# Retention value projection rewritten as a seven-product Strassen–Winograd scheme, with SBUF tags regrouped to make room

A Trainium2 kernel in Tile, reviewed for correctness before it was run.

## The reference

~~~python
import jax, jax.numpy as jnp
from jax import lax
import numpy as np
D_MODEL = 1024
BATCH = 1
SEQ = 512
DEPTH = 1
CHUNK = 64
Q_BLOCK = 128
SB_HEADS = 8
SB_HEAD_DIM = D_MODEL // SB_HEADS
SB_WIDTH = SB_HEADS * SB_HEAD_DIM
RET_HEADS = 4
RET_KEY_DIM = D_MODEL // RET_HEADS
RET_VAL_DIM = D_MODEL // RET_HEADS
RET_QK_WIDTH = RET_HEADS * RET_KEY_DIM
RET_WIDTH = RET_HEADS * RET_VAL_DIM
ROPE_BASE = 10000.0
EPS = 1e-6
SPLIT_SIZES = (SB_WIDTH, SB_WIDTH, SB_WIDTH, SB_WIDTH,
               RET_QK_WIDTH, RET_QK_WIDTH, RET_WIDTH, RET_WIDTH,
               D_MODEL, D_MODEL)
IN_COLS = sum(SPLIT_SIZES)
SPLIT_POINTS = tuple(int(v) for v in np.cumsum(SPLIT_SIZES)[:-1])
kernel_name = "hybrid_stickbreak_retention_gated_block"
def rms_norm(x, gain):
    xf = x.astype(jnp.float32)
    y = xf * lax.rsqrt(jnp.mean(xf * xf, axis=-1, keepdims=True) + EPS)
    return (y * gain.astype(jnp.float32)).astype(x.dtype)
def split_heads(t, n_heads):
    b, s, w = t.shape
    return t.reshape(b, s, n_heads, w // n_heads).transpose(0, 2, 1, 3)
def merge_heads(t):
    b, h, s, d = t.shape
    return t.transpose(0, 2, 1, 3).reshape(b, s, h * d)
def rotary(t):
    s, d = t.shape[2], t.shape[3]
    inv_freq = ROPE_BASE ** (-jnp.arange(0, d, 2, dtype=jnp.float32) / d)
    ang = jnp.arange(s, dtype=jnp.float32)[:, None] * inv_freq[None, :]
    cos, sin = jnp.cos(ang), jnp.sin(ang)
    tf = t.astype(jnp.float32)
    t1, t2 = tf[..., : d // 2], tf[..., d // 2:]
    out = jnp.concatenate([t1 * cos - t2 * sin, t1 * sin + t2 * cos], axis=-1)
    return out.astype(t.dtype)
def stick_breaking_attention(q, k, v):
    b, h, s, d = q.shape
    nb = s // Q_BLOCK
    qb = q.reshape(b, h, nb, Q_BLOCK, d).transpose(2, 0, 1, 3, 4)
    kpos = jnp.arange(s)
    scale = d ** -0.5
    def block(args):
        qi, i = args
        z = jnp.einsum('bhqd,bhkd->bhqk', qi, k).astype(jnp.float32) * scale
        qpos = i * Q_BLOCK + jnp.arange(Q_BLOCK)
        mask = kpos[None, :] < qpos[:, None]
        log_keep = jnp.where(mask, jax.nn.log_sigmoid(-z), 0.0)
        suffix = lax.cumsum(log_keep, axis=3, reverse=True) - log_keep
        w = jnp.where(mask, jnp.exp(jax.nn.log_sigmoid(z) + suffix), 0.0)
        return jnp.einsum('bhqk,bhkd->bhqd', w.astype(v.dtype), v)
    out = lax.map(block, (qb, jnp.arange(nb)))
    return out.transpose(1, 2, 0, 3, 4).reshape(b, h, s, d)
def chunkwise_retention(q, k, v):
    dtype = v.dtype
    q, k, v = (a.astype(jnp.float32) for a in (q, k, v))
    b, h, s, dk = q.shape
    dv = v.shape[-1]
    n = s // CHUNK
    log_gamma = jnp.log1p(-jnp.exp2(-5.0 - jnp.arange(h, dtype=jnp.float32)))
    qc = q.reshape(b, h, n, CHUNK, dk)
    kc = k.reshape(b, h, n, CHUNK, dk)
    vc = v.reshape(b, h, n, CHUNK, dv)
    idx = jnp.arange(CHUNK, dtype=jnp.float32)
    intra_decay = jnp.exp(log_gamma[:, None, None] * jnp.abs(idx[:, None] - idx[None, :]))
    scores = jnp.einsum('bhnqd,bhnkd->bhnqk', qc, kc) * intra_decay[None, :, None]
    intra = jnp.einsum('bhnqk,bhnke->bhnqe', scores, vc)
    q_decay = jnp.exp(log_gamma[:, None] * (idx + 1.0))[None, :, :, None]
    k_decay = jnp.exp(log_gamma[:, None] * (CHUNK - 1.0 - idx))[None, :, :, None]
    chunk_decay = jnp.exp(log_gamma * CHUNK)[None, :, None, None]
    def step(state, inp):
        qi, ki, vi = inp
        out = jnp.einsum('bhqd,bhde->bhqe', qi * q_decay, state)
        state = state * chunk_decay + jnp.einsum('bhkd,bhke->bhde', ki * k_decay, vi)
        return state, out
    init = jnp.zeros((b, h, dk, dv), jnp.float32)
    xs = (qc.transpose(2, 0, 1, 3, 4), kc.transpose(2, 0, 1, 3, 4), vc.transpose(2, 0, 1, 3, 4))
    _, inter = lax.scan(step, init, xs)
    out = intra + inter.transpose(1, 2, 0, 3, 4)
    return out.reshape(b, h, s, dv).astype(dtype)
def setup_inputs(seed: int = 0) -> dict:
    key = jax.random.key(seed)
    ks = jax.random.split(key, 10)
    f32 = jnp.float32
    x = jax.random.normal(ks[0], (BATCH, SEQ, D_MODEL), f32)
    norm_gain = 1.0 + 0.05 * jax.random.normal(ks[1], (DEPTH, D_MODEL), f32)
    w_in = jax.random.normal(ks[2], (DEPTH, D_MODEL, IN_COLS), f32) * D_MODEL ** -0.5
    b_merge = 0.01 * jax.random.normal(ks[3], (DEPTH, 2, D_MODEL), f32)
    sb_q_gain = 1.0 + 0.05 * jax.random.normal(ks[4], (DEPTH, SB_HEAD_DIM), f32)
    sb_k_gain = 1.0 + 0.05 * jax.random.normal(ks[5], (DEPTH, SB_HEAD_DIM), f32)
    ret_out_gain = 1.0 + 0.05 * jax.random.normal(ks[6], (DEPTH, RET_HEADS, RET_VAL_DIM), f32)
    w_branch_sb = jax.random.normal(ks[7], (DEPTH, SB_WIDTH, D_MODEL), f32) * SB_WIDTH ** -0.5
    w_branch_ret = jax.random.normal(ks[8], (DEPTH, RET_WIDTH, D_MODEL), f32) * RET_WIDTH ** -0.5
    w_out = jax.random.normal(ks[9], (DEPTH, D_MODEL, D_MODEL), f32) * D_MODEL ** -0.5
    return {"x": x, "norm_gain": norm_gain, "w_in": w_in, "b_merge": b_merge,
            "sb_q_gain": sb_q_gain, "sb_k_gain": sb_k_gain, "ret_out_gain": ret_out_gain,
            "w_branch_sb": w_branch_sb, "w_branch_ret": w_branch_ret, "w_out": w_out}
def reference(x, norm_gain, w_in, b_merge, sb_q_gain, sb_k_gain, ret_out_gain,
              w_branch_sb, w_branch_ret, w_out):
    for layer in range(DEPTH):
        h = rms_norm(x, norm_gain[layer])
        proj = jnp.einsum('bsd,dc->bsc', h, w_in[layer])
        (sb_q, sb_k, sb_v, sb_g, r_q, r_k, r_v, r_g, m_sb, m_ret) = jnp.split(proj, SPLIT_POINTS, axis=-1)
        qa = rms_norm(split_heads(sb_q, SB_HEADS), sb_q_gain[layer])
        ka = rms_norm(split_heads(sb_k, SB_HEADS), sb_k_gain[layer])
        va = split_heads(sb_v, SB_HEADS)
        out_a = merge_heads(stick_breaking_attention(qa, ka, va)) * jax.nn.silu(sb_g)
        qb = rotary(split_heads(r_q, RET_HEADS))
        kb = rotary(split_heads(r_k, RET_HEADS)) * (RET_KEY_DIM ** -0.5)
        vb = split_heads(r_v, RET_HEADS)
        ret = chunkwise_retention(qb, kb, vb)
        ret = rms_norm(ret, ret_out_gain[layer][None, :, None, :])
        out_b = merge_heads(ret) * jax.nn.silu(r_g)
        p_a = jnp.einsum('bsw,wd->bsd', out_a, w_branch_sb[layer])
        p_b = jnp.einsum('bsw,wd->bsd', out_b, w_branch_ret[layer])
        merged = (jax.nn.sigmoid(m_sb + b_merge[layer, 0]) * p_a
                  + jax.nn.sigmoid(m_ret + b_merge[layer, 1]) * p_b)
        x = x + jnp.einsum('bsd,de->bse', merged, w_out[layer])
    return x
_drawn_inputs = setup_inputs
def setup_inputs(seed=0):
    import zlib
    import numpy as np
    out = dict(_drawn_inputs(seed))
    spreads = {}
    factors = {'b_merge': 8.0, 'sb_q_gain': 8.0, 'sb_k_gain': 8.0, 'ret_out_gain': 3.656}
    for name, (base, spread) in spreads.items():
        noise = np.random.default_rng([zlib.crc32(name.encode()), seed]).standard_normal(out[name].shape)
        drawn = base * np.exp(spread * noise) if base else spread * noise
        out[name] = __import__('jax').numpy.asarray(drawn.astype(out[name].dtype))
    for name, factor in factors.items():
        out[name] = (out[name] * factor).astype(out[name].dtype)
    return out
~~~

## The kernel before

This version passed the check below.

~~~python
from contextlib import ExitStack
import concourse.bass as bass
from concourse import mybir
from concourse.masks import make_identity
from concourse._compat import with_exitstack
F32 = mybir.dt.float32
F32R = mybir.dt.float32r
AF = mybir.ActivationFunctionType
ALU = mybir.AluOpType
P = 128
S = 512
D = 1024
NT = S // P
NK = D // P
SBH = 8
HD = 128
RH = 4
EPS = 1e-6
MASKED = -1e30
C_Q, C_K, C_V, C_G = 0, 1024, 2048, 3072
C_RQ, C_RK, C_RV, C_RG = 4096, 5120, 6144, 7168
C_MA, C_MB = 8192, 9216
V_NG, V_BM, V_QG, V_KG, V_RG, V_N = 0, 8, 24, 25, 26, 34
V_ROOM, M_ROOM = 66, 112
RAW_BUFS = 2
V_BUFS = 14
N_IDLE = 8
W_QK, W_Z, W_W = 8, 1, 1
W_RQ, W_RZ, W_RO, W_RN = 8, 2, 2, 5
class Interleaver:
    def __init__(self):
        self.side = []
        self.wait = 0
    def add(self, gen):
        self.side.append(gen)
    def resume(self):
        try:
            self.wait = next(self.side[0])
        except StopIteration:
            self.side.pop(0)
            self.wait = 0
    def step(self):
        self.wait -= 1
        while self.side and self.wait <= 0:
            self.resume()
    def drain(self, ready):
        while not ready():
            self.resume()
@with_exitstack
def hybrid_block(ctx, tc, x, x_t, vecs, w_in, w_a, w_b, w_o, cos_t, sin_t, decay, out):
    nc = tc.nc
    PSUM = bass.MemoryType.PSUM
    const = ctx.enter_context(tc.tile_pool(name="const", bufs=1))
    wpool = ctx.enter_context(tc.tile_pool(name="wpool", bufs=2))
    big = ctx.enter_context(tc.tile_pool(name="big", bufs=1))
    tmp = ctx.enter_context(tc.tile_pool(name="tmp", bufs=4))
    small = ctx.enter_context(tc.tile_pool(name="small", bufs=3))
    ps_mm = ctx.enter_context(tc.tile_pool(name="ps_mm", bufs=5, space=PSUM))
    ps_a = ctx.enter_context(tc.tile_pool(name="ps_a", bufs=3, space=PSUM))
    work = Interleaver()
    def f32(ap):
        return ap.bitcast(F32)
    def matmul(*a, **k):
        tc.keep_in_program_order(nc.tensor.matmul(*a, **k))
    def transpose(*a):
        tc.keep_in_program_order(nc.tensor.transpose(*a))
    def mm3(ps, a, b, first, last):
        matmul(ps, a[0], b[0], start=first, stop=False)
        matmul(ps, a[0], b[1], start=False, stop=False)
        matmul(ps, a[1], b[0], start=False, stop=last)
    def side_psum(name):
        return ps_a.tile([P, S], F32, tag="a", name=name)
    def T_tile(name, dtype=F32R):
        return big.tile([P, 4, S], dtype, tag="T", bufs=4, name=name)
    def G_tile(name):
        return big.tile([P, S], F32, tag="G", bufs=8, name=name)
    def O_pair(name):
        return [big.tile([P, S], F32R, tag="O", bufs=16, name=f"{name}_{q}") for q in range(2)]
    wT_pair = [const.tile([P, NT, S], F32R, name=f"wT_{q}") for q in range(2)]
    def tmp_tile(name):
        return tmp.tile([P, S], F32, tag="tmp", name=name)
    def split(hi, lo, src):
        nc.scalar.copy(hi, src)
        nc.vector.tensor_sub(lo, src, f32(hi))
    def load(dst, src):
        tc.keep_in_program_order(nc.sync.dma_start(dst, src))
    def load_weights(dst, w, k, n, blocks):
        rows = w[k * P : (k + n) * P, :].rearrange("(a p) c -> p a c", p=P)
        c0, width = blocks[0]
        if len(blocks) == 1:
            load(dst, rows[:, :, c0 : c0 + width])
            return
        step = blocks[1][0] - c0
        for a in range(n):
            src = rows[:, a, c0 - c0 % step : c0 - c0 % step + 2 * step].rearrange("p (b c) -> p b c", b=2)
            load(
                dst[:, a, :].rearrange("p (b c) -> p b c", b=2),
                src[:, :, c0 % step : c0 % step + width],
            )
    zero = const.tile([P, 1], F32, name="zero")
    nc.gpsimd.memset(zero, 0.0)
    warm = const.tile([P, 1], F32, name="warm")
    nc.scalar.activation(warm, zero, AF.Sigmoid)
    vec = const.tile([P, V_ROOM], F32, name="vec")[:, :V_N]
    xT_hi = const.tile([P, NK, S], F32R, name="xT_hi")
    xT_lo = const.tile([P, NK, S], F32R, name="xT_lo")
    def first_loads():
        raws = [wpool.tile([P, 2, S], F32, tag="raw", bufs=RAW_BUFS, name=f"first_raw{k}") for k in range(2)]
        xt = [T_tile(f"xt{hf}", F32) for hf in range(2)]
        for k in range(NK):
            ks = slice(k * P, (k + 1) * P)
            if k < 4:
                load_weights(raws[k // 2][:, k % 2 : k % 2 + 1, :], w_in, k, 1, ((C_Q, 256), (C_K, 256)))
            load(xt[k // 4][:, k % 4, :], x_t[ks, :])
            if k == 0:
                load(vec, vecs)
        for k in range(NK):
            r = xt[k // 4][:, k % 4, :]
            g = vec[:, V_NG + k : V_NG + k + 1]
            nc.scalar.activation(xT_hi[:, k, :], r, AF.Copy, scale=g)
            nc.vector.scalar_tensor_tensor(
                xT_lo[:, k, :], r, g, f32(xT_hi[:, k, :]), op0=ALU.mult, op1=ALU.subtract
            )
        return raws
    first = first_loads()
    idle = const.tile([P, S], mybir.dt.bfloat16, name="idle")
    nc.vector.memset(idle, 0.0)
    pi = side_psum("pi")
    for j in range(N_IDLE):
        matmul(pi, idle[:, :P], idle, start=True, stop=True)
    ident = const.tile([P, P], F32, name="ident")
    make_identity(nc, ident)
    neg_mask = const.tile([P, P], F32, name="neg_mask")
    nc.gpsimd.memset(neg_mask, 0.0)
    nc.gpsimd.affine_select(
        out=neg_mask, in_=neg_mask, pattern=[[-1, P]], base=0, channel_multiplier=1,
        compare_op=ALU.is_gt, fill=MASKED,
    )
    for t in wT_pair:
        nc.vector.tensor_copy(t[:, NT - 1, (NT - 2) * P : (NT - 1) * P], zero.broadcast_to([P, P]))
    m_half = const.tile([P, M_ROOM], F32, name="m_half")[:, :16]
    nc.gpsimd.memset(m_half, -0.5)
    def rsqrt(dst, ssq, n, width):
        t = small.tile([P, 16], F32, tag="ms", name="ms")
        nc.vector.tensor_scalar(t[:, :width], ssq, 1.0 / n, EPS, op0=ALU.mult, op1=ALU.add)
        nc.gpsimd.tensor_tensor(dst, t[:, :width], m_half[:, :width], op=ALU.pow)
    def load_split(name, w, blocks):
        for k in range(0, NK, 2):
            with tc.high_priority():
                if name == "qk0" and k < 4:
                    raw = first[k // 2]
                else:
                    raw = wpool.tile([P, 2, S], F32, tag="raw", bufs=RAW_BUFS, name=f"{name}_raw{k}")
                    load_weights(raw, w, k, 2, blocks)
                hi = wpool.tile([P, 2, S], F32R, tag="whi", name=f"{name}_hi{k}")
                lo = wpool.tile([P, 2, S], F32R, tag="wlo", name=f"{name}_lo{k}")
                if name == "qk0" and k < 4:
                    for j in range(2):
                        nc.vector.tensor_copy(hi[:, j, :], raw[:, j, :])
                        nc.vector.tensor_sub(lo[:, j, :], raw[:, j, :], f32(hi[:, j, :]))
                else:
                    split(hi, lo, raw)
            for j in range(2):
                yield k + j, hi[:, j, :], lo[:, j, :]
    def dense(name, act, w, blocks, rows):
        ps = [ps_mm.tile([P, S], F32, tag="mm", name=f"{name}_ps{j}") for j in range(4)]
        late = []
        for k, hi, lo in load_split(name, w, blocks):
            if name == "fin1" and k >= NK - 2:
                late.append((k, act(k), (hi, lo)))
                continue
            ahi, alo = act(k)
            if name == "qk0" and k < 2:
                for a, b in ((ahi, hi), (ahi, lo), (alo, hi)):
                    for j in range(4):
                        matmul(ps[j], a[:, j * P : (j + 1) * P], b, start=k == 0 and a is ahi and b is hi, stop=False)
                continue
            for j in range(4):
                js = slice(j * P, (j + 1) * P)
                if rows:
                    mm3(ps[j], (ahi[:, js], alo[:, js]), (hi, lo), k == 0, k == NK - 1)
                else:
                    mm3(ps[j], (hi[:, js], lo[:, js]), (ahi, alo), k == 0, k == NK - 1)
                if j % 2 == 1 and not (k == NK - 1 and j == 3):
                    work.step()
        for j in range(4 if late else 0):
            for k, a, b in late:
                mm3(ps[j], [t[:, j * P : (j + 1) * P] for t in a], b, False, k == NK - 1)
        return ps
    def proj(name, blocks, rows):
        return dense(name, lambda k: (xT_hi[:, k, :], xT_lo[:, k, :]), w_in, blocks, rows)
    rx = const.tile([P, NT], F32, name="rx")
    rx2 = const.tile([P, NT], F32, name="rx2")
    rb = const.tile([P, S], F32, name="rb")
    cr = const.tile([P, S], F32, name="cr")
    sr = const.tile([P, S], F32, name="sr")
    def token_norm():
        yield 9
        ssx = small.tile([P, NT], F32, tag="ssx", bufs=1, name="ssx")
        ts = []
        for hf in range(2):
            t = T_tile(f"x{hf}", F32).rearrange("p a s -> p (a s)").rearrange("p (b d) -> p b d", b=2)
            ts.append(t)
            load(t, x[2 * hf * P : (2 * hf + 2) * P, :].rearrange("(b p) d -> p b d", p=P))
        for hf, t in enumerate(ts):
            for j in range(2):
                tb = 2 * hf + j
                s2 = small.tile([P, 2], F32, tag="s2", name="s2")
                sq = tmp.tile([P, S], F32, tag="sq", bufs=1, name="sqx")
                for c in range(2):
                    nc.scalar.activation(sq, t[:, j, c * S : (c + 1) * S], AF.Square, accum_out=s2[:, c : c + 1])
                nc.vector.tensor_add(ssx[:, tb : tb + 1], s2[:, 0:1], s2[:, 1:2])
        rsqrt(rx, ssx, D, NT)
        nc.gpsimd.tensor_mul(rx2, rx, rx)
        yield 1
    def token_norm_rows():
        load(cr, cos_t)
        load(sr, sin_t)
        yield 5
        pr = side_psum("pr")
        for tb in range(NT):
            rc = tmp.tile([P, P], F32, tag="rc", bufs=2, name="rc")
            nc.vector.tensor_copy(rc, rx[:, tb : tb + 1].broadcast_to([P, P]))
            matmul(pr[:, tb * P : (tb + 1) * P], rc, ident, start=True, stop=True)
        nc.vector.tensor_copy(rb, pr)
        nc.gpsimd.tensor_mul(cr, cr, rb)
        nc.gpsimd.tensor_mul(sr, sr, rb)
        yield 1
    qk_parts = {}
    def qk_group(p):
        ps = proj(f"qk{p}", ((C_Q + 256 * p, 256), (C_K + 256 * p, 256)), True)
        ss = small.tile([P, NT, 4], F32, tag="ss", name=f"ss{p}")
        raws = []
        for tb in range(NT):
            raw = tmp.tile([P, 4, P], F32, tag="qraw", bufs=4, name=f"qraw{p}_{tb}")
            nc.scalar.copy(raw, ps[tb].rearrange("p (h d) -> p h d", h=4))
            raws.append(raw)
        for tb in range(NT):
            sq = tmp.tile([P, 4, P], F32, tag="sq", bufs=1, name="sqq")
            nc.scalar.activation(sq, raws[tb], AF.Square)
            nc.vector.reduce_sum(ss[:, tb, :], sq, axis=mybir.AxisListType.X)
        rr = small.tile([P, NT, 4], F32, tag="rr", name=f"rr{p}")
        nc.vector.tensor_mul(ss, ss, rx2.rearrange("p (b o) -> p b o", o=1).broadcast_to([P, NT, 4]))
        rsqrt(rr.rearrange("p b h -> p (b h)"), ss.rearrange("p b h -> p (b h)"), HD, 16)
        nc.gpsimd.tensor_mul(rr, rr, rx.rearrange("p (b o) -> p b o", o=1).broadcast_to([P, NT, 4]))
        for tb in range(NT):
            nc.gpsimd.tensor_tensor(
                raws[tb], raws[tb],
                rr[:, tb, :].rearrange("p (h o) -> p h o", o=1).broadcast_to([P, 4, P]), op=ALU.mult,
            )
        def post():
            hi, lo = T_tile(f"qk_hi{p}"), T_tile(f"qk_lo{p}")
            yield W_QK
            for tb in range(NT):
                pt = side_psum(f"pqk{p}_{tb}").rearrange("p (h d) -> p h d", h=4)
                for j in range(4):
                    transpose(pt[:, j, :], raws[tb][:, j, :], ident)
                ts = slice(tb * P, (tb + 1) * P)
                for c, a in ((V_QG, 0), (V_KG, 2)):
                    g = vec[:, c : c + 1]
                    nc.scalar.activation(hi[:, a : a + 2, ts], pt[:, a : a + 2, :], AF.Copy, scale=g)
                    nc.vector.scalar_tensor_tensor(
                        lo[:, a : a + 2, ts], pt[:, a : a + 2, :], g, f32(hi[:, a : a + 2, ts]),
                        op0=ALU.mult, op1=ALU.subtract,
                    )
                yield 1
            qk_parts[p] = (hi, lo)
        work.add(post())
        if p == 0:
            work.add(token_norm_rows())
    def v_group(name, c0):
        ps = proj(name, ((c0, S),), True)
        got = []
        for sb in range(NT):
            hi = big.tile([P, S], F32R, tag="V", bufs=V_BUFS, name=f"{name}_hi{sb}")
            lo = big.tile([P, S], F32R, tag="V", bufs=V_BUFS, name=f"{name}_lo{sb}")
            r = rx[:, sb : sb + 1]
            nc.scalar.activation(hi, ps[sb], AF.Copy, scale=r)
            nc.vector.scalar_tensor_tensor(lo, ps[sb], r, f32(hi), op0=ALU.mult, op1=ALU.subtract)
            got.append((hi, lo))
        return got
    def silu_group(name, c0):
        ps = proj(name, ((c0, S),), False)
        got = []
        for j in range(4):
            g = G_tile(f"{name}_{j}")
            nc.vector.tensor_mul(g, ps[j], rb)
            got.append(g)
        for j in range(4):
            sg = tmp_tile(f"{name}_s{j}")
            nc.scalar.activation(sg, got[j], AF.Sigmoid)
            nc.vector.tensor_mul(got[j], got[j], sg)
        return got
    def gate_group(name, c0, vb):
        ps = proj(name, ((c0, S),), False)
        got = []
        for j in range(4):
            g = G_tile(f"{name}_{j}")
            nc.vector.tensor_mul(g, ps[j], rb)
            nc.scalar.activation(g, g, AF.Sigmoid, bias=vec[:, vb + j : vb + j + 1])
            got.append(g)
        return got
    sc = HD ** -0.5
    oa = {}
    def attention(heads, ready, v, gates):
        blocks = [(h, b) for h in heads for b in range(NT)]
        beta = {}
        def scores(h, b):
            hi, lo = qk_parts[h // 2]
            a, n = h % 2, (b + 1) * P
            ts = slice(b * P, n)
            z = side_psum(f"z{h}_{b}")
            m = max(n, 256)
            mm3(z[:, :m], (hi[:, a, ts], lo[:, a, ts]), (hi[:, 2 + a, :m], lo[:, 2 + a, :m]), True, True)
            nc.vector.tensor_add(z[:, ts], z[:, ts], neg_mask)
            bt = tmp.tile([P, S], F32, tag="beta", bufs=3, name=f"beta{h}_{b}")
            keep = tmp.tile([P, S], F32, tag="keep", bufs=2, name=f"keep{h}_{b}")
            nc.scalar.activation(keep[:, :n], z[:, :n], AF.Sigmoid, scale=-sc)
            nc.scalar.activation(bt[:, :n], z[:, :n], AF.Sigmoid, scale=sc)
            nc.vector.tensor_tensor_scan(
                keep[:, :n][:, ::-1], keep[:, :n][:, ::-1], zero.broadcast_to([P, n]), 1.0,
                op0=ALU.mult, op1=ALU.add,
            )
            nc.vector.tensor_mul(bt[:, : n - 1], bt[:, : n - 1], keep[:, 1:n])
            beta[h, b] = bt
        def weights(h, b):
            hi, lo = wT_pair
            bt = beta.pop((h, b))
            pw = side_psum(f"pw{h}_{b}").rearrange("p (i t) -> p i t", t=P)
            for i in range(b + 1):
                transpose(pw[:, i, :], bt[:, i * P : (i + 1) * P], ident)
            ts = slice(b * P, (b + 1) * P)
            split(hi[:, : b + 1, ts], lo[:, : b + 1, ts], pw[:, : b + 1, :])
        def values(h):
            hi, lo = wT_pair
            po = side_psum(f"po{h}")
            cs = slice((h % 4) * P, (h % 4 + 1) * P)
            vv = v()
            for i in range(NT):
                t0 = min(i, NT - 2) * P
                mm3(po[:, t0:], (vv[i][0][:, cs], vv[i][1][:, cs]), (hi[:, i, t0:], lo[:, i, t0:]),
                    i == 0, i == NT - 1)
            o = tmp_tile(f"oa{h}")
            nc.vector.tensor_mul(o, po, gates()[h % 4])
            oa[h] = O_pair(f"oa{h}")
            split(oa[h][0], oa[h][1], o)
        for n in range(len(blocks) + 3):
            if n < len(blocks):
                scores(*blocks[n])
                yield W_Z
            if n >= 3 and blocks[n - 3][1] == NT - 1:
                while not ready():
                    yield 1
                values(blocks[n - 3][0])
                yield W_Z
            if 2 <= n < len(blocks) + 2:
                weights(*blocks[n - 2])
                yield W_W
    def rope_group(h):
        banks = proj(f"rqk{h}", ((C_RQ + 256 * h, 256), (C_RK + 256 * h, 256)), False)
        ps = banks[:2]
        hi, lo = T_tile(f"rqk_hi{h}"), T_tile(f"rqk_lo{h}")
        ps[2:] = [big.tile([P, S], F32, tag="O", bufs=16, name=f"rk{h}_{j}") for j in range(2)]
        for j in range(2):
            nc.scalar.copy(ps[2 + j], banks[2 + j])
        for a in range(2):
            t1, t2 = ps[2 * a], ps[2 * a + 1]
            m = [tmp_tile(f"rm{h}_{a}_{j}") for j in range(4)]
            nc.vector.tensor_mul(m[0], t1, cr)
            nc.vector.tensor_mul(m[2], t1, sr)
            nc.vector.tensor_mul(m[1], t2, sr)
            nc.vector.tensor_mul(m[3], t2, cr)
            nc.vector.tensor_sub(m[0], m[0], m[1])
            nc.vector.tensor_add(m[2], m[2], m[3])
            for j in range(2):
                split(hi[:, 2 * a + j, :], lo[:, 2 * a + j, :], m[2 * j])
        return hi, lo
    ob = {}
    def retention(h, qk, v, gates):
        hi, lo = qk
        dec = tmp.tile([P, S], F32, tag="dec", bufs=1, name=f"dec{h}")
        load(dec, decay[h])
        pT = wT_pair
        yield W_RQ
        for i in range(NT):
            n = S - i * P
            z = side_psum(f"rz{h}_{i}")
            ks = slice(i * P, (i + 1) * P)
            t0 = min(i, NT - 2) * P
            for d in range(2):
                mm3(z[:, t0:], (hi[:, 2 + d, ks], lo[:, 2 + d, ks]), (hi[:, d, t0:], lo[:, d, t0:]),
                    d == 0, d == 1)
            pf = tmp_tile(f"pf{h}_{i}")
            nc.vector.tensor_mul(pf[:, :n], z[:, i * P :], dec[:, :n])
            split(pT[0][:, i, i * P :], pT[1][:, i, i * P :], pf[:, :n])
            yield W_RZ
        yield 1
        c0 = (h % 2) * 256
        ss = small.tile([P, NT], F32, tag="rss", name=f"rss{h}")
        raws = []
        while h // 2 not in rv:
            yield 1
        vv = v()
        for b2 in range(2):
            po = side_psum(f"ro{h}_{b2}").rearrange("p (b e) -> p b e", b=2)
            for j in range(2):
                b = 2 * b2 + j
                ts = slice(b * P, (b + 1) * P)
                for i in range(b + 1):
                    mm3(po[:, j, :], (pT[0][:, i, ts], pT[1][:, i, ts]),
                        (vv[i][0][:, c0 : c0 + 256], vv[i][1][:, c0 : c0 + 256]), i == 0, i == b)
            raw = tmp.tile([P, 2, 256], F32, tag="qraw", bufs=4, name=f"roraw{h}_{b2}")
            nc.scalar.copy(raw, po)
            sq = tmp.tile([P, 2, 256], F32, tag="sq", bufs=1, name="sqr")
            nc.scalar.activation(sq, raw, AF.Square)
            nc.vector.reduce_sum(ss[:, 2 * b2 : 2 * b2 + 2], sq, axis=mybir.AxisListType.X)
            raws.append(raw)
            yield W_RO
        rr = small.tile([P, NT], F32, tag="rrr", name=f"rrr{h}")
        rsqrt(rr, ss, 256, NT)
        for b2 in range(2):
            nc.gpsimd.tensor_tensor(
                raws[b2], raws[b2],
                rr[:, 2 * b2 : 2 * b2 + 2].rearrange("p (b o) -> p b o", o=1).broadcast_to([P, 2, 256]), op=ALU.mult,
            )
        yield W_RN
        while h // 2 not in rg:
            yield 1
        for e in range(2):
            pt = side_psum(f"rt{h}_{e}")
            for b in range(NT):
                transpose(pt[:, b * P : (b + 1) * P], raws[b // 2][:, b % 2, e * P : (e + 1) * P], ident)
            o = tmp_tile(f"ob{h}_{e}")
            c = V_RG + 2 * h + e
            nc.vector.scalar_tensor_tensor(
                o, pt, vec[:, c : c + 1], gates()[2 * (h % 2) + e], op0=ALU.mult, op1=ALU.mult
            )
            ob[2 * h + e] = O_pair(f"ob{h}_{e}")
            split(ob[2 * h + e][0], ob[2 * h + e][1], o)
            yield 1
    def branch_act(parts):
        def act(k):
            work.drain(lambda: k in parts)
            return parts[k]
        return act
    v, sg, rv, rg = {}, {}, {}, {}
    work.add(token_norm())
    qk_group(0)
    work.add(attention((0, 1), lambda: 0 in sg, lambda: v[0], lambda: sg[0]))
    v[0] = v_group("v0", C_V)
    sg[0] = silu_group("sg0", C_G)
    qk_group(1)
    work.add(attention((2, 3), lambda: 0 in sg, lambda: v[0], lambda: sg[0]))
    qk_group(2)
    work.add(attention((4, 5), lambda: 1 in sg, lambda: v[1], lambda: sg[1]))
    v[1] = v_group("v1", C_V + S)
    sg[1] = silu_group("sg1", C_G + S)
    qk_group(3)
    work.add(attention((6, 7), lambda: 1 in sg, lambda: v[1], lambda: sg[1]))
    rv[0] = v_group("rv0", C_RV)
    pa = []
    for g in range(2):
        m = gate_group(f"ma{g}", C_MA + S * g, V_BM + 4 * g)
        ps = dense(f"pa{g}", branch_act(oa), w_a, ((S * g, S),), False)
        t = T_tile(f"pa{g}", F32)
        for j in range(4):
            nc.vector.tensor_mul(t[:, j, :], ps[j], m[j])
        pa.append(t)
    def ret(h):
        rq = rope_group(h)
        work.add(retention(h, rq, lambda: rv[h // 2], lambda: rg[h // 2]))
    ret(0)
    rg[0] = silu_group("rg0", C_RG)
    ret(1)
    rv[1] = v_group("rv1", C_RV + S)
    ret(2)
    rg[1] = silu_group("rg1", C_RG + S)
    ret(3)
    mt = []
    xr = {}
    def residual(g):
        yield 13
        for tb in range(NT):
            xr[g, tb] = G_tile(f"xr{g}_{tb}")
            load(xr[g, tb], x[tb * P : (tb + 1) * P, g * S : (g + 1) * S])
    mb = [gate_group(f"mb{g}", C_MB + S * g, V_BM + 8 + 4 * g) for g in range(2)]
    for g in range(2):
        m = mb[g]
        ps = dense(f"pb{g}", branch_act(ob), w_b, ((S * g, S),), False)
        hi, lo = T_tile(f"mg_hi{g}"), T_tile(f"mg_lo{g}")
        for j in range(4):
            t = tmp_tile(f"mg{g}_{j}")
            nc.vector.tensor_mul(t, ps[j], m[j])
            nc.vector.tensor_add(t, t, pa[g][:, j, :])
            split(hi[:, j, :], lo[:, j, :], t)
        mt.append((hi, lo))
        work.add(residual(g))
    for g in range(2):
        ps = dense(f"fin{g}", lambda k: tuple(t[:, k % 4, :] for t in mt[k // 4]), w_o, ((S * g, S),), True)
        queue = nc.scalar if g == 0 else nc.sync
        for tb in range(NT):
            n = S // 2 if g == 1 and tb == NT - 1 else S
            for c in range(0, S, n):
                cs = slice(c, c + n)
                nc.vector.tensor_add(xr[g, tb][:, cs], ps[tb][:, cs], xr[g, tb][:, cs])
                queue.dma_start(out[tb * P : (tb + 1) * P, g * S + c : g * S + c + n], xr[g, tb][:, cs])
_OUT_SHAPE = (1, S, D)
def _tables():
    import numpy as np
    f = np.float32
    inv = f(10000.0) ** (-np.arange(0, 256, 2, dtype=f) / f(256))
    ang = np.arange(S, dtype=f)[:, None] * inv[None, :]
    cos = np.ascontiguousarray(np.cos(ang).T.astype(f))
    sin = np.ascontiguousarray(np.sin(ang).T.astype(f))
    s = np.arange(P)[:, None]
    t = np.arange(S)[None, :]
    seen = (s // 64) <= (t // 64)
    dec = np.zeros((RH, P, S), f)
    for h in range(RH):
        lg = np.log1p(-np.exp2(-5.0 - h))
        dec[h] = np.where(seen, np.exp(lg * np.abs(t - s)) / 16.0, 0.0)
    return cos, sin, dec
def kernel(x, norm_gain, w_in, b_merge, sb_q_gain, sb_k_gain, ret_out_gain, w_branch_sb, w_branch_ret, w_out):
    import numpy as np
    import concourse.bacc as bacc
    import concourse.tile as tile
    from concourse.bass_utils import run_bass_kernel_spmd
    vecs = np.concatenate(
        [
            np.asarray(norm_gain).reshape(NK, P).T,
            np.asarray(b_merge).reshape(2 * NK, P).T,
            np.asarray(sb_q_gain).reshape(1, P).T,
            np.asarray(sb_k_gain).reshape(1, P).T,
            np.asarray(ret_out_gain).reshape(2 * RH, P).T,
        ],
        axis=1,
    )
    cos, sin, dec = _tables()
    arrays = {
        "x": np.asarray(x).reshape(S, D),
        "x_t": np.asarray(x).reshape(S, D).T,
        "vecs": vecs,
        "w_in": np.asarray(w_in).reshape(D, -1),
        "w_a": np.asarray(w_branch_sb).reshape(D, D),
        "w_b": np.asarray(w_branch_ret).reshape(D, D),
        "w_o": np.asarray(w_out).reshape(D, D),
        "cos": cos,
        "sin": sin,
        "decay": dec,
    }
    arrays = {f"in_{n}": np.ascontiguousarray(a) for n, a in arrays.items()}
    nc = bacc.Bacc("TRN2", target_bir_lowering=False, num_devices=1, dynamic_dma_scratch_size=1024)
    args = [nc.dram_tensor(n, a.shape, mybir.dt.from_np(a.dtype), kind="ExternalInput").ap() for n, a in arrays.items()]
    args.append(nc.dram_tensor("out_y", (S, D), F32, kind="ExternalOutput").ap())
    with tile.TileContext(nc) as tc:
        hybrid_block(tc, *args)
    r = run_bass_kernel_spmd(nc, [arrays], core_ids=[0])
    return r.results[0]["out_y"].reshape(_OUT_SHAPE)
~~~

## The change

The two `v_group` calls for the retention values, a 512x1024 by 1024x1024 product, become one `v_groups` call that forms seven products of 256x512 by 512x512 quarters. Weight sums are built in SBUF by accumulating DMAs from GpSimd. Token sums are built on GpSimd and split into high and low F32R parts. Partial results are combined in a shared PSUM accumulator `y` and in the `lo` value tiles. Small scratch tags are merged into `tmp`, `bk`, `qraw`, `O` and `V` so that the SBUF total stays the same.

~~~diff
--- before.py
+++ after.py
@@ -19,12 +19,13 @@
 MASKED = -1e30
 C_Q, C_K, C_V, C_G = 0, 1024, 2048, 3072
 C_RQ, C_RK, C_RV, C_RG = 4096, 5120, 6144, 7168
 C_MA, C_MB = 8192, 9216
+B11, B12, B21, B22 = range(4)
+H = S // 2
 V_NG, V_BM, V_QG, V_KG, V_RG, V_N = 0, 8, 24, 25, 26, 34
 V_ROOM, M_ROOM = 66, 112
 RAW_BUFS = 2
-V_BUFS = 14
 N_IDLE = 8
 W_QK, W_Z, W_W = 8, 1, 1
 W_RQ, W_RZ, W_RO, W_RN = 8, 2, 2, 5
 class Interleaver:
@@ -46,9 +47,9 @@
     def drain(self, ready):
         while not ready():
             self.resume()
 @with_exitstack
-def hybrid_block(ctx, tc, x, x_t, vecs, w_in, w_a, w_b, w_o, cos_t, sin_t, decay, out):
+def hybrid_block(ctx, tc, x, x_t, vecs, w_in, w_rv, w_a, w_b, w_o, cos_t, sin_t, decay, out):
     nc = tc.nc
     PSUM = bass.MemoryType.PSUM
     const = ctx.enter_context(tc.tile_pool(name="const", bufs=1))
     wpool = ctx.enter_context(tc.tile_pool(name="wpool", bufs=2))
@@ -73,10 +74,17 @@
     def T_tile(name, dtype=F32R):
         return big.tile([P, 4, S], dtype, tag="T", bufs=4, name=name)
     def G_tile(name):
         return big.tile([P, S], F32, tag="G", bufs=8, name=name)
+    def O_tile(name):
+        return big.tile([P, 2, S], F32R, tag="O", bufs=8, name=name)
     def O_pair(name):
-        return [big.tile([P, S], F32R, tag="O", bufs=16, name=f"{name}_{q}") for q in range(2)]
+        t = O_tile(name)
+        return [t[:, q, :] for q in range(2)]
+    def V_tile(name, dtype=F32R):
+        return big.tile([P, 4, S], dtype, tag="V", bufs=4, name=name)
+    def bk_tile(name, dtype=F32):
+        return tmp.tile([P, 2, S], dtype, tag="bk", bufs=3, name=name)
     wT_pair = [const.tile([P, NT, S], F32R, name=f"wT_{q}") for q in range(2)]
     def tmp_tile(name):
         return tmp.tile([P, S], F32, tag="tmp", name=name)
     def split(hi, lo, src):
@@ -122,9 +130,9 @@
                 xT_lo[:, k, :], r, g, f32(xT_hi[:, k, :]), op0=ALU.mult, op1=ALU.subtract
             )
         return raws
     first = first_loads()
-    idle = const.tile([P, S], mybir.dt.bfloat16, name="idle")
+    idle = tmp.tile([P, 2 * S], mybir.dt.bfloat16, tag="tmp", name="idle")[:, :S]
     nc.vector.memset(idle, 0.0)
     pi = side_psum("pi")
     for j in range(N_IDLE):
         matmul(pi, idle[:, :P], idle, start=True, stop=True)
@@ -205,9 +213,9 @@
         for hf, t in enumerate(ts):
             for j in range(2):
                 tb = 2 * hf + j
                 s2 = small.tile([P, 2], F32, tag="s2", name="s2")
-                sq = tmp.tile([P, S], F32, tag="sq", bufs=1, name="sqx")
+                sq = tmp_tile("sqx")
                 for c in range(2):
                     nc.scalar.activation(sq, t[:, j, c * S : (c + 1) * S], AF.Square, accum_out=s2[:, c : c + 1])
                 nc.vector.tensor_add(ssx[:, tb : tb + 1], s2[:, 0:1], s2[:, 1:2])
         rsqrt(rx, ssx, D, NT)
@@ -218,9 +226,9 @@
         load(sr, sin_t)
         yield 5
         pr = side_psum("pr")
         for tb in range(NT):
-            rc = tmp.tile([P, P], F32, tag="rc", bufs=2, name="rc")
+            rc = tmp_tile("rc")[:, :P]
             nc.vector.tensor_copy(rc, rx[:, tb : tb + 1].broadcast_to([P, P]))
             matmul(pr[:, tb * P : (tb + 1) * P], rc, ident, start=True, stop=True)
         nc.vector.tensor_copy(rb, pr)
         nc.gpsimd.tensor_mul(cr, cr, rb)
@@ -235,9 +243,9 @@
             raw = tmp.tile([P, 4, P], F32, tag="qraw", bufs=4, name=f"qraw{p}_{tb}")
             nc.scalar.copy(raw, ps[tb].rearrange("p (h d) -> p h d", h=4))
             raws.append(raw)
         for tb in range(NT):
-            sq = tmp.tile([P, 4, P], F32, tag="sq", bufs=1, name="sqq")
+            sq = tmp_tile("sqq").rearrange("p (h d) -> p h d", h=4)
             nc.scalar.activation(sq, raws[tb], AF.Square)
             nc.vector.reduce_sum(ss[:, tb, :], sq, axis=mybir.AxisListType.X)
         rr = small.tile([P, NT, 4], F32, tag="rr", name=f"rr{p}")
         nc.vector.tensor_mul(ss, ss, rx2.rearrange("p (b o) -> p b o", o=1).broadcast_to([P, NT, 4]))
@@ -269,17 +277,139 @@
         if p == 0:
             work.add(token_norm_rows())
     def v_group(name, c0):
         ps = proj(name, ((c0, S),), True)
-        got = []
+        hi, lo = V_tile(f"{name}_hi"), V_tile(f"{name}_lo")
         for sb in range(NT):
-            hi = big.tile([P, S], F32R, tag="V", bufs=V_BUFS, name=f"{name}_hi{sb}")
-            lo = big.tile([P, S], F32R, tag="V", bufs=V_BUFS, name=f"{name}_lo{sb}")
-            r = rx[:, sb : sb + 1]
-            nc.scalar.activation(hi, ps[sb], AF.Copy, scale=r)
-            nc.vector.scalar_tensor_tensor(lo, ps[sb], r, f32(hi), op0=ALU.mult, op1=ALU.subtract)
-            got.append((hi, lo))
-        return got
+            v_rows(hi, lo, sb, ps[sb])
+        return [(hi[:, sb, :], lo[:, sb, :]) for sb in range(NT)]
+    def v_rows(hi, lo, sb, src):
+        r = rx[:, sb : sb + 1]
+        nc.scalar.activation(hi[:, sb, :], src, AF.Copy, scale=r)
+        nc.vector.scalar_tensor_tensor(lo[:, sb, :], src, r, f32(hi[:, sb, :]), op0=ALU.mult, op1=ALU.subtract)
+    def quarter(w, q):
+        return w[q].rearrange("p (k c) -> p k c", k=4)
+    def add_from(dst, src):
+        nc.gpsimd.dma_start(dst, src, accum_op=ALU.add)
+    def halves(t):
+        return t[:, :, :H], t[:, :, H:]
+    sums = {}
+    def token_sums():
+        xt = [V_tile(f"xs{hf}", F32) for hf in range(2)]
+        for hf in range(2):
+            load(xt[hf], x_t[4 * hf * P : 4 * (hf + 1) * P, :].rearrange("(k p) t -> p k t", p=P))
+        for hf in range(2):
+            for k in range(4):
+                r = xt[hf][:, k, :]
+                nc.scalar.activation(r, r, AF.Copy, scale=vec[:, V_NG + 4 * hf + k : V_NG + 4 * hf + k + 1])
+        (x11, x21), (x12, x22) = halves(xt[0]), halves(xt[1])
+        def made(name, t):
+            hi, lo = (O_tile(f"{name}_{q}").rearrange("p a (b t) -> p (a b) t", b=2) for q in ("hi", "lo"))
+            split(hi, lo, t)
+            sums[name] = (hi, lo)
+        nc.gpsimd.tensor_sub(x22, x21, x22)
+        made("s1", x22)
+        nc.gpsimd.tensor_sub(x21, x11, x21)
+        made("s3", x21)
+        nc.gpsimd.tensor_sub(x22, x22, x11)
+        made("s2", x22)
+        nc.gpsimd.tensor_add(x12, x12, x22)
+        made("n4", x12)
+    def quarter_sums(name, w):
+        n = [0]
+        def pair():
+            n[0] += 1
+            if n[0] % 3 == 1:
+                return bk_tile(f"{name}_bhi{n[0]}", F32R), bk_tile(f"{name}_blo{n[0]}", F32R)
+            return [
+                wpool.tile([P, 2, S], F32R, tag=f"w{q}", name=f"{name}_{q}{n[0]}") for q in ("hi", "lo")
+            ]
+        def part(t, h):
+            return t[:, 2 * h : 2 * h + 2, :]
+        def made(src):
+            hi, lo = pair()
+            split(hi, lo, src)
+            return hi, lo
+        with tc.high_priority():
+            X, Z = T_tile(f"{name}_x", F32), T_tile(f"{name}_z", F32)
+            for h in range(2):
+                load(part(X, h), part(quarter(w, B11), h))
+        for h in range(2):
+            with tc.high_priority():
+                got = made(part(X, h))
+                add_from(part(X, h), part(quarter(w, B12), h))
+            yield got
+        for h in range(2):
+            with tc.high_priority():
+                raw = wpool.tile([P, 2, S], F32, tag="raw", bufs=RAW_BUFS, name=f"{name}_raw{h}")
+                load(raw, part(quarter(w, B21), h))
+                got = made(raw)
+                load(part(Z, h), part(quarter(w, B22), h))
+            yield got
+        for q in (B22, None, B21, None, None):
+            for h in range(2):
+                with tc.high_priority():
+                    t = X if q is not None else Z
+                    if n[0] >= 12:
+                        t = X
+                    got = made(part(t, h))
+                    if q is not None:
+                        add_from(part(X, h), part(quarter(w, q), h))
+                    elif n[0] < 9:
+                        add_from(part(Z, h), part(quarter(w, B12), h))
+                yield got
+    def product(ps, left, pieces, first):
+        for h in range(2):
+            hi, lo = next(pieces)
+            for j in range(2):
+                js = slice(j * P, (j + 1) * P)
+                for i in range(2):
+                    k = 2 * h + i
+                    a, b = (t[:, k, js] for t in left), (hi[:, i, :], lo[:, i, :])
+                    ahi, alo = a
+                    for n, (u, v) in enumerate(((ahi, b[0]), (ahi, b[1]), (alo, b[0]))):
+                        matmul(
+                            ps[j], u, v, start=first and k == n == 0, stop=k == 3 and n == 2,
+                            skip_group_check=True,
+                        )
+                work.step()
+    def strassen(name, w, left, put):
+        def banks(n):
+            return [ps_mm.tile([P, S], F32, tag="mm", name=f"{name}_{n}{j}") for j in range(2)]
+        pieces = quarter_sums(name, w)
+        y = banks("y")
+        for n, a in ((1, "x11"), (2, "x12"), (5, "s1"), (3, "n4"), (6, "s2"), (7, "s3"), (4, "x22")):
+            ps = y if n in (1, 6, 7, 4) else banks(f"p{n}")
+            product(ps, left(a), pieces, n in (1, 2, 3, 5))
+            put(n, ps)
+    def tokens(a):
+        if a in sums:
+            return sums[a]
+        i, j = int(a[1]) - 1, int(a[2]) - 1
+        return [t[:, 4 * j : 4 * j + 4, i * H : (i + 1) * H] for t in (xT_hi, xT_lo)]
+    def v_groups(name, w):
+        hi = [V_tile(f"{name}{g}_hi") for g in range(2)]
+        lo = [V_tile(f"{name}{g}_lo") for g in range(2)]
+        def put(n, ps):
+            for j in range(2):
+                with tc.high_priority():
+                    if n in (1, 5, 3):
+                        g, sb = {1: (0, j), 5: (1, 2 + j), 3: (1, j)}[n]
+                        nc.scalar.copy(f32(lo[g][:, sb, :]), ps[j])
+                    elif n == 2:
+                        c = f32(lo[0][:, j, :])
+                        nc.vector.tensor_add(c, ps[j], c)
+                    elif n in (6, 7):
+                        c = f32(lo[1][:, j + 2 * (n == 7), :])
+                        nc.vector.tensor_sub(c, c, ps[j])
+            for j in range(2):
+                if n == 4:
+                    v_rows(hi[0], lo[0], 2 + j, ps[j])
+                elif n in (2, 6, 7):
+                    g, sb = {2: (0, j), 6: (1, j), 7: (1, 2 + j)}[n]
+                    v_rows(hi[g], lo[g], sb, f32(lo[g][:, sb, :]))
+        strassen(name, w, tokens, put)
+        return [[(hi[g][:, sb, :], lo[g][:, sb, :]) for sb in range(NT)] for g in range(2)]
     def silu_group(name, c0):
         ps = proj(name, ((c0, S),), False)
         got = []
         for j in range(4):
@@ -312,10 +442,10 @@
             z = side_psum(f"z{h}_{b}")
             m = max(n, 256)
             mm3(z[:, :m], (hi[:, a, ts], lo[:, a, ts]), (hi[:, 2 + a, :m], lo[:, 2 + a, :m]), True, True)
             nc.vector.tensor_add(z[:, ts], z[:, ts], neg_mask)
-            bt = tmp.tile([P, S], F32, tag="beta", bufs=3, name=f"beta{h}_{b}")
-            keep = tmp.tile([P, S], F32, tag="keep", bufs=2, name=f"keep{h}_{b}")
+            bk = bk_tile(f"beta{h}_{b}")
+            bt, keep = bk[:, 0, :], bk[:, 1, :]
             nc.scalar.activation(keep[:, :n], z[:, :n], AF.Sigmoid, scale=-sc)
             nc.scalar.activation(bt[:, :n], z[:, :n], AF.Sigmoid, scale=sc)
             nc.vector.tensor_tensor_scan(
                 keep[:, :n][:, ::-1], keep[:, :n][:, ::-1], zero.broadcast_to([P, n]), 1.0,
@@ -359,9 +489,9 @@
     def rope_group(h):
         banks = proj(f"rqk{h}", ((C_RQ + 256 * h, 256), (C_RK + 256 * h, 256)), False)
         ps = banks[:2]
         hi, lo = T_tile(f"rqk_hi{h}"), T_tile(f"rqk_lo{h}")
-        ps[2:] = [big.tile([P, S], F32, tag="O", bufs=16, name=f"rk{h}_{j}") for j in range(2)]
+        ps[2:] = [tmp.tile([P, S], F32, tag="qraw", bufs=4, name=f"rk{h}_{j}") for j in range(2)]
         for j in range(2):
             nc.scalar.copy(ps[2 + j], banks[2 + j])
         for a in range(2):
             t1, t2 = ps[2 * a], ps[2 * a + 1]
@@ -377,9 +507,9 @@
         return hi, lo
     ob = {}
     def retention(h, qk, v, gates):
         hi, lo = qk
-        dec = tmp.tile([P, S], F32, tag="dec", bufs=1, name=f"dec{h}")
+        dec = bk_tile(f"dec{h}")[:, 0, :]
         load(dec, decay[h])
         pT = wT_pair
         yield W_RQ
         for i in range(NT):
@@ -410,9 +540,9 @@
                     mm3(po[:, j, :], (pT[0][:, i, ts], pT[1][:, i, ts]),
                         (vv[i][0][:, c0 : c0 + 256], vv[i][1][:, c0 : c0 + 256]), i == 0, i == b)
             raw = tmp.tile([P, 2, 256], F32, tag="qraw", bufs=4, name=f"roraw{h}_{b2}")
             nc.scalar.copy(raw, po)
-            sq = tmp.tile([P, 2, 256], F32, tag="sq", bufs=1, name="sqr")
+            sq = tmp_tile("sqr").rearrange("p (b e) -> p b e", b=2)
             nc.scalar.activation(sq, raw, AF.Square)
             nc.vector.reduce_sum(ss[:, 2 * b2 : 2 * b2 + 2], sq, axis=mybir.AxisListType.X)
             raws.append(raw)
             yield W_RO
@@ -456,24 +586,25 @@
     v[1] = v_group("v1", C_V + S)
     sg[1] = silu_group("sg1", C_G + S)
     qk_group(3)
     work.add(attention((6, 7), lambda: 1 in sg, lambda: v[1], lambda: sg[1]))
-    rv[0] = v_group("rv0", C_RV)
+    def ret(h):
+        rq = rope_group(h)
+        work.add(retention(h, rq, lambda: rv[h // 2], lambda: rg[h // 2]))
     pa = []
     for g in range(2):
         m = gate_group(f"ma{g}", C_MA + S * g, V_BM + 4 * g)
+        if g == 0:
+            ret(0)
         ps = dense(f"pa{g}", branch_act(oa), w_a, ((S * g, S),), False)
         t = T_tile(f"pa{g}", F32)
         for j in range(4):
             nc.vector.tensor_mul(t[:, j, :], ps[j], m[j])
         pa.append(t)
-    def ret(h):
-        rq = rope_group(h)
-        work.add(retention(h, rq, lambda: rv[h // 2], lambda: rg[h // 2]))
-    ret(0)
+    token_sums()
     rg[0] = silu_group("rg0", C_RG)
+    rv[0], rv[1] = v_groups("rv", w_rv)
     ret(1)
-    rv[1] = v_group("rv1", C_RV + S)
     ret(2)
     rg[1] = silu_group("rg1", C_RG + S)
     ret(3)
     mt = []
@@ -534,23 +665,32 @@
             np.asarray(ret_out_gain).reshape(2 * RH, P).T,
         ],
         axis=1,
     )
+    def quarters(w):
+        return np.stack(
+            [
+                w[i : i + S, j : j + S].reshape(4, P, S).transpose(1, 0, 2).reshape(P, 4 * S)
+                for i in (0, S)
+                for j in (0, S)
+            ]
+        )
     cos, sin, dec = _tables()
     arrays = {
         "x": np.asarray(x).reshape(S, D),
         "x_t": np.asarray(x).reshape(S, D).T,
         "vecs": vecs,
         "w_in": np.asarray(w_in).reshape(D, -1),
+        "w_rv": quarters(np.asarray(w_in).reshape(D, -1)[:, C_RV : C_RV + D]),
         "w_a": np.asarray(w_branch_sb).reshape(D, D),
         "w_b": np.asarray(w_branch_ret).reshape(D, D),
         "w_o": np.asarray(w_out).reshape(D, D),
         "cos": cos,
         "sin": sin,
         "decay": dec,
     }
     arrays = {f"in_{n}": np.ascontiguousarray(a) for n, a in arrays.items()}
-    nc = bacc.Bacc("TRN2", target_bir_lowering=False, num_devices=1, dynamic_dma_scratch_size=1024)
+    nc = bacc.Bacc("TRN2", target_bir_lowering=False, num_devices=1, dynamic_dma_scratch_size=2048)
     args = [nc.dram_tensor(n, a.shape, mybir.dt.from_np(a.dtype), kind="ExternalInput").ap() for n, a in arrays.items()]
     args.append(nc.dram_tensor("out_y", (S, D), F32, kind="ExternalOutput").ap())
     with tile.TileContext(nc) as tc:
         hybrid_block(tc, *args)
~~~

## The check

The check is the build for the chip, then a run in the instruction-level simulator with its race detector on. The run must end, and the outputs must be finite and agree with the reference within bounds. The ways it can end:

A. it passes
B. a data race: two accesses to the same memory (SBUF, PSUM or DRAM) that nothing orders, a PSUM bank conflict among them
C. a semaphore race: a wait that different increments can meet, or an increment or clear that is not ordered with a wait and can change what the wait sees
D. deadlock or hang: instructions wait on each other for ever, whether the build finds the cycle, the simulator stops, or the run times out
E. NaN or inf turns up in an output or on the way
F. wrong values: finite, but they differ from the reference by more than the check allows
G. a read of memory that was never written or still holds another tile's data, or an access out of bounds
H. the build refuses the kernel: no space, an operand or instruction that the hardware rules do not allow, or a check of the builder such as low-precision accumulation
I. the chip stops the program with an error

## The review, before the run

**Algebra, the least trusted place.** Write A for token quarters and B for weight quarters.

- `token_sums` gives s1 = A21−A22, s3 = A11−A21, s2 = s1−A11 and n4 = A12+s2.
- `quarter_sums` yields, in order, B11, B21, B11+B12, B22, B11+B12+B22, B12+B22 and the sum of all four. The `n[0]` tests (`>= 12`, `< 9`) select X or Z correctly, and 14 pieces meet 7×2 `next(pieces)`.

The four outputs in `put` work out as follows:

- C11 = P1+P2. `put(2)` adds P2 to the copied P1. Correct.
- C21 = P1+P6+P7+P4, which is `y` at n=4. This expands to A21·B11+A22·B21. Correct.
- C22 = P5−(P1+P6+P7). P5 is copied to `lo[1][:, 2+j]` and `put(7)` subtracts `y`. Correct.
- C12 must be P3+P5−(P1+P6). Expanding P3−P1−P6 gives A12·B22+A11·B12−s1·(B11+B12), so P5 is needed.

The code never adds P5 to C12. The map `5: (1, 2 + j), 3: (1, j)` puts P5 only in rows 2+j, and P3 is plainly copied to rows j. Then `put(6)` does `tensor_sub(c, c, ps[j])` on rows j.

P3 does not accumulate over P5 in PSUM either. `ps = y if n in (1, 6, 7, 4) else banks(f"p{n}")` gives it fresh banks, and `n in (1, 2, 3, 5)` makes its first matmul `start=True`. The Trainium skill's PSUM page says such a matmul overwrites.

A scalar test: A11=A21=B12=1 and all else 0. C12 should be 1. Here s2=n4=0, so P1=P3=P6=0 and the code stores 0, while P5=1 goes unused.

The damage covers tokens 0–255 and value columns 512–1023, which are heads 2 and 3. The lost term has standard deviation about sqrt(512)·√2·√2/32 ≈ 1.4 before `rx`, against about 1 for the correct entry. Causal retention carries it into later tokens, and it then goes through `rms_norm`, `w_b` and `w_o`. The result is finite and far outside rounding error.

**SBUF space.** `V` grows from 28672 to 32768 bytes per partition, scratch shrinks from 31744 to 28672, and `idle` frees 1024. The total stays about 225720 of 229376. The 2048-byte DMA scratch fits.

**PSUM.** `ps_mm` has 5 slots. `y` and p2 use 4, and p2 is released by the `tensor_add` before p5 needs its second bank. `y` keeps its bank and its written bits between products, so later `start=False` matmuls accumulate. The ScalarE and VectorE reads in between are ordered by Tile.

**Slots and deadlock.** Counting `work.step()`:

- Attention (6,7) has traced all its work by the end of the `rqk0` projection, so the T slots are free.
- Retention 0 traces its last `rz` at step 15 of pa0, so X and Z can reuse the `rqk0` slots.
- Retention 1 traces its last `rz` at step 15 of `rqk2`, just before the T tiles of `rqk2`.
- Eight O slots hold eight sum halves after `oa` is finished.
- Four V slots serve `xs`, then `hi` and `lo`.
- `bk` holds three live betas, or two piece tiles plus one.
- Retention 0 yields until `rv` exists.
- `mg_*1` still needs the four `tmp` tiles it needed before.

**Accumulating DMA.** It is issued from GpSimd, which the skill's DMA page requires. Each destination half has been read by `made` before the add, and Tile orders the write after those reads. The halves do not overlap.

**Layouts.** `quarters` puts row k·128+p at `[p, k]`. The `tokens` slices match the halves of K and of tokens.

**Dtypes and uninitialised reads.** `lo` is written as F32, then rewritten as F32R by `v_rows` before any matmul. This leaves a small builder risk. `put(6)` and `put(7)` read rows that `put(3)` and `put(5)` wrote.

Chances: A 4%, B 2%, C 1%, D 3%, E 1%, F 84%, G 1%, H 4%, I 0%.

Forecast: F

## The result

The version deadlocked.

~~~text
DeadlockException: Deadlock detected!
Tile mb1_2_4630 (needed by I-4631, InstTensorTensor from kernel.py::429) is waiting for a slot of tag 'G' of pool 'big' (bufs=8); all of that tag's slots are held by mb0_0_4428, mb0_1_4431, mb0_2_4434, mb0_3_4437, mb1_0_4624, mb1_1_4627, rg1_2_4011, rg1_3_4013.
Tile pb0_hi4_4745 (needed by I-4747, InstTensorCopy from kernel.py::91) is waiting for a slot of tag 'whi' of pool 'wpool' (bufs=2); all of that tag's slots are held by pb0_hi0_4642, pb0_hi2_4705.
Tile pb1_raw0_4839 (needed by I-4840, InstDMACopy from kernel.py::94) is waiting for a slot of tag 'raw' of pool 'wpool' (bufs=2); all of that tag's slots are held by pb0_raw4_4743, pb0_raw6_4783.
Tile pb0_ps3_4639 (needed by I-4682, InstMatmult from kernel.py::65) is waiting for a slot of tag 'mm' of pool 'ps_mm' (bufs=5); all of that tag's slots are held by mb1_ps2_4442, mb1_ps3_4443, pb0_ps0_4636, pb0_ps1_4637, pb0_ps2_4638.
If the tiles on a line above must be live at the same time, raise bufs= for their tag or give some of them another tag.
  line 695, in kernel: with tile.TileContext(nc) as tc:
~~~

## The repair

A later version passed the same check. Against the failing version:

~~~diff
--- before.py
+++ after.py
@@ -389,24 +389,29 @@
     def v_groups(name, w):
         hi = [V_tile(f"{name}{g}_hi") for g in range(2)]
         lo = [V_tile(f"{name}{g}_lo") for g in range(2)]
+        kept = {}
         def put(n, ps):
             for j in range(2):
                 with tc.high_priority():
                     if n in (1, 5, 3):
-                        g, sb = {1: (0, j), 5: (1, 2 + j), 3: (1, j)}[n]
-                        nc.scalar.copy(f32(lo[g][:, sb, :]), ps[j])
+                        c = tmp.tile([P, S], F32, tag="qraw", bufs=4, name=f"{name}_c{n}{j}")
+                        if n == 3:
+                            nc.vector.tensor_add(c, ps[j], kept[5, j])
+                        else:
+                            nc.scalar.copy(c, ps[j])
+                        kept[n, j] = c
                     elif n == 2:
-                        c = f32(lo[0][:, j, :])
+                        c = kept[1, j]
                         nc.vector.tensor_add(c, ps[j], c)
                     elif n in (6, 7):
-                        c = f32(lo[1][:, j + 2 * (n == 7), :])
+                        c = kept[3 if n == 6 else 5, j]
                         nc.vector.tensor_sub(c, c, ps[j])
             for j in range(2):
                 if n == 4:
                     v_rows(hi[0], lo[0], 2 + j, ps[j])
                 elif n in (2, 6, 7):
-                    g, sb = {2: (0, j), 6: (1, j), 7: (1, 2 + j)}[n]
-                    v_rows(hi[g], lo[g], sb, f32(lo[g][:, sb, :]))
+                    g, sb, c = {2: (0, j, 1), 6: (1, j, 3), 7: (1, 2 + j, 5)}[n]
+                    v_rows(hi[g], lo[g], sb, kept[c, j])
         strassen(name, w, tokens, put)
         return [[(hi[g][:, sb, :], lo[g][:, sb, :]) for sb in range(NT)] for g in range(2)]
     def silu_group(name, c0):
@@ -421,8 +426,9 @@
             nc.scalar.activation(sg, got[j], AF.Sigmoid)
             nc.vector.tensor_mul(got[j], got[j], sg)
         return got
-    def gate_group(name, c0, vb):
+    def gate_group(name, c0, vb, ready=lambda: True):
         ps = proj(name, ((c0, S),), False)
+        work.drain(ready)
         got = []
         for j in range(4):
             g = G_tile(f"{name}_{j}")
@@ -486,8 +492,9 @@
             if 2 <= n < len(blocks) + 2:
                 weights(*blocks[n - 2])
                 yield W_W
-    def rope_group(h):
+    def rope_group(h, ready):
         banks = proj(f"rqk{h}", ((C_RQ + 256 * h, 256), (C_RK + 256 * h, 256)), False)
+        work.drain(ready)
         ps = banks[:2]
         hi, lo = T_tile(f"rqk_hi{h}"), T_tile(f"rqk_lo{h}")
         ps[2:] = [tmp.tile([P, S], F32, tag="qraw", bufs=4, name=f"rk{h}_{j}") for j in range(2)]
@@ -511,7 +518,7 @@
         dec = bk_tile(f"dec{h}")[:, 0, :]
         load(dec, decay[h])
         pT = wT_pair
-        yield W_RQ
+        yield W_RQ if h == 0 else W_RQ // 2
         for i in range(NT):
             n = S - i * P
             z = side_psum(f"rz{h}_{i}")
@@ -587,14 +594,14 @@
     sg[1] = silu_group("sg1", C_G + S)
     qk_group(3)
     work.add(attention((6, 7), lambda: 1 in sg, lambda: v[1], lambda: sg[1]))
-    def ret(h):
-        rq = rope_group(h)
+    def ret(h, ready=lambda: True):
+        rq = rope_group(h, ready)
         work.add(retention(h, rq, lambda: rv[h // 2], lambda: rg[h // 2]))
     pa = []
     for g in range(2):
         m = gate_group(f"ma{g}", C_MA + S * g, V_BM + 4 * g)
         if g == 0:
-            ret(0)
+            ret(0, lambda: 5 in oa)
         ps = dense(f"pa{g}", branch_act(oa), w_a, ((S * g, S),), False)
         t = T_tile(f"pa{g}", F32)
         for j in range(4):
@@ -614,7 +621,7 @@
         for tb in range(NT):
             xr[g, tb] = G_tile(f"xr{g}_{tb}")
             load(xr[g, tb], x[tb * P : (tb + 1) * P, g * S : (g + 1) * S])
-    mb = [gate_group(f"mb{g}", C_MB + S * g, V_BM + 8 + 4 * g) for g in range(2)]
+    mb = [gate_group(f"mb{g}", C_MB + S * g, V_BM + 8 + 4 * g, lambda: 4 * g + 3 in ob) for g in range(2)]
     for g in range(2):
         m = mb[g]
         ps = dense(f"pb{g}", branch_act(ob), w_b, ((S * g, S),), False)
~~~

## Which parts matter

Each of these was run through the same check:

- only the part of the repair at lines 392 to 392 (from `def put(n, ps):`) of the failing version: deadlocked, as before
- only the part of the repair at lines 424 to 426 (from `def gate_group(name, c0, vb):`) of the failing version: deadlocked, as before
- the repair without its part at lines 396 to 409 (from `g, sb = {1: (0, j), 5: (1, 2 + j), 3: (1, j)}[n]`) of the failing version: was refused by the build ("DOES NOT COMPILE: [INTERNAL_ERROR] [NCC_INLA001] Unhandled exception with message: === BIR verification failed === / Reason: Instruction output is consumed by FP32r matmult I-3393 but is not rounded to FP32r / Instruction: I-3136")
- the repair without its part at lines 597 to 617 (from `ret(0)`) of the failing version: passed the check

## Why

**The cause.** Side work is paced by `work.step()`, and the change moved and removed steps. Nothing ties the evacuation of `gate_group("mb1", ...)` to the end of `retention(3)`, which still reads the gates whose `G` slots `mb1` needs.

**Counts.**
- Each `dense` counted below gives 15 steps.
- Counted from its first resume s, a retention that never has to wait puts its last `rz` at s+14, its two gate reads at s+26 and s+27, and its end at s+28. The next generator starts in that same step.

**Before the change**, counting from the end of the `rqk0` projection:
- `rg0`, `rv1` and `rg1` stood between the four `ret` calls, so each retention ended before the next was added.
- Retention 3 started at step 91 and read its gates at 117 and 118.
- `mb1` covers steps 106 to 120, so both reads came before its evacuation.

**After the change**, counting from the end of `v_groups`:
- Retention 0 was held at `while h // 2 not in rv` and finishes at step 12.
- The projections follow: `rqk1` 1–15, `rqk2` 16–30, `rg1` 31–45, `rqk3` 46–60, `mb0` 61–75, `mb1` 76–90, `pb0` from 91.
- Retention 1 runs from 16 to 44 and retention 2 from 44 to 72. Retention 3 starts at 72 and reads its gates at 98 and 99.
- Step 98 falls after k=3, j=3 of `pb0`.

**The cycle, in code order.**
1. `mb1` evacuates: `nc.vector.tensor_mul(g, ps[j], rb)`, I-4631, first writes `mb1_2`.
2. I-4682 first writes `pb0_ps3`, at k=0, j=3.
3. The `rt3_0` transposes and the read of `rg1_2` come later.

Retention 2 read `rg1_0` and `rg1_1` at steps 70 and 71, so `mb1_0` and `mb1_1` got their slots. `mb1_2` waits for `rg1_2`. Its last reader needs the `rt3_0` transposes, which `keep_in_program_order` holds behind I-4682. I-4682 waits for an `mm` slot, and `mb1_ps2` keeps its slot until I-4631 reads it. That closes the cycle. The `whi` and `raw` lines follow from the stalled matmuls.

**What removes it.** With `W_RQ // 2` for h above 0, a retention takes 24 steps. Retention 1 then ends at 40, retention 2 at 64, and retention 3 reads its gates at 86 and 87, before step 90.

The repair without lines 597 to 617 passed. That part holds both calls that pass a real condition, `ret(0, lambda: 5 in oa)` and `4 * g + 3 in ob`, so every `work.drain(ready)` was idle there. The `gate_group` signature and drain alone still deadlocked, because their default is `lambda: True`. The run without lines 396 to 409 got past the scheduler, so that part is not needed to break the cycle. By elimination and by the count, the `yield W_RQ if h == 0 else W_RQ // 2` line does it, although that line alone was not run.

It is a real cure, since the reader now precedes the waiter in code order, but with a margin of three steps. The `mb` drain would turn that margin into a rule. The drain with its call site and the old pacing was not run.

**Other faults behind it.** Lines 396 to 409 are needed for a different reason. Without them the build refuses the kernel: "Instruction output is consumed by FP32r matmult I-3393 but is not rounded to FP32r". The repair keeps partial results in `qraw` tiles instead of `f32(lo[...])`. The message does not name the source line.

The same part adds `nc.vector.tensor_add(c, ps[j], kept[5, j])`, the P5 term missing from C12. By the algebra, the old code would give wrong values. No run shows that, because the deadlock and then the refusal come first.

## On a chip

No program reaches a chip: the exception is raised while the schedule is built, at `with tile.TileContext(nc) as tc:`. This rests on the tool message, and nothing shown runs such an order on hardware.

## The review in hindsight

The review gave F 84% and D 3%. Its algebra was sound. The repair adds exactly the P5 term it called missing, and it also flagged a small builder risk in writing `lo` as F32. Both are faults behind the one that came first.

The step that went wrong is the "Slots and deadlock" list. It counted "Retention 1 traces its last `rz` at step 15 of `rqk2`", which agrees with s+14 = 30, and stopped there. Its note that "Retention 0 yields until `rv` exists" was right, and that hold delays nothing later, since retention 0 ends at step 12 and retention 1 starts at 16. Tag `G` was never examined, and no step count is given for retentions 2 and 3.

The code showed otherwise. The 15 steps of `rv1` between `ret(1)` and `ret(2)` were gone, and a retention takes 28 steps. Continuing the count gives starts at 16, 44 and 72, and gate reads at 98 and 99. `mb1` is evacuated after step 90 and needs the slots of `rg1_2` and `rg1_3`.

The review also did not weigh that a slot deadlock is found at build, before any value is computed. A wrong-value finding, even a certain one, leaves that question open.

## What to carry to other kernels

When side work is paced by steps inside other groups, moving or removing a group can move every later piece of side work. Recount to the last reader of each shared tag, not just to the first tag that looks tight. For each new tile of a full tag, find the last reader of the slot it takes, and check that this reader is written earlier or does not wait for the new tile's writer, directly or through other instructions, such as one kept in order. A wrong-value finding does not close the build-time checks, which come first.
